# A change to a kernel

A Trainium2 kernel in Tile. Each change is traced through the code before it is run; then its result is given, and at the end why.

## The inputs

From the reference program:

~~~python
D_MODEL = 1024
BATCH = 1
SEQ = 2048
DEPTH = 1
CTX_LEN = 256
GRID_W = 64
D_FOURIER = 512
N_FOURIER_GROUPS = 4
FOURIER_GROUP = D_FOURIER // N_FOURIER_GROUPS
D_RET = 512
N_RET_HEADS = 4
RET_HEAD_DIM = D_RET // N_RET_HEADS
D_MIX = D_FOURIER + D_RET
IN_SPLITS = (D_FOURIER, 2 * D_FOURIER, 2 * D_FOURIER + D_RET,
             2 * D_FOURIER + 2 * D_RET, 2 * D_FOURIER + 3 * D_RET)
D_IN = 2 * D_FOURIER + 4 * D_RET
RET_CHUNK = 128
ROPE_BASE = 10000.0
QK_SCALE = RET_HEAD_DIM ** -0.5
EPS = 1e-6
kernel_name = "hymba_fnet_retnet_prefix_dit_block"
_drawn_inputs = setup_inputs
def setup_inputs(seed: int = 0) -> dict:
    key = jax.random.key(seed)
    ks = jax.random.split(key, 16)
    n = jax.random.normal
    base_gamma = 1.0 - 2.0 ** (-5.0 - np.arange(N_RET_HEADS, dtype=np.float32))
    base_logit = jnp.asarray(np.log(base_gamma / (1.0 - base_gamma)), jnp.float32)
    return {
        "x": n(ks[0], (BATCH, SEQ, D_MODEL), jnp.float32),
        "c": n(ks[1], (BATCH, D_MODEL), jnp.float32),
        "ctx": n(ks[2], (BATCH, CTX_LEN, D_MODEL), jnp.float32),
        "c_ctx": n(ks[3], (D_MODEL,), jnp.float32),
        "w_ada": n(ks[4], (DEPTH, D_MODEL, 3 * D_MODEL), jnp.float32) * (0.5 * D_MODEL ** -0.5),
        "b_ada": n(ks[5], (DEPTH, 3 * D_MODEL), jnp.float32) * 0.01,
        "g_pre": 1.0 + 0.02 * n(ks[6], (DEPTH, D_MODEL), jnp.float32),
        "g_post": 1.0 + 0.02 * n(ks[7], (DEPTH, D_MODEL), jnp.float32),
        "w_in": n(ks[8], (DEPTH, D_MODEL, D_IN), jnp.float32) * D_MODEL ** -0.5,
        "w_fourier": n(ks[9], (DEPTH, N_FOURIER_GROUPS, FOURIER_GROUP, FOURIER_GROUP), jnp.float32) * FOURIER_GROUP ** -0.5,
        "decay_logit": base_logit[None, None, :] + 0.05 * n(ks[10], (DEPTH, 2, N_RET_HEADS), jnp.float32),
        "ret_gn_gain": 1.0 + 0.02 * n(ks[11], (DEPTH, D_RET), jnp.float32),
        "w_out": n(ks[12], (DEPTH, D_MIX, D_MODEL), jnp.float32) * D_MIX ** -0.5,
    }
def setup_inputs(seed=0):
    import zlib
    import numpy as np
    out = dict(_drawn_inputs(seed))
    spreads = {}
    factors = {'b_ada': 4.183, 'g_pre': 5.489, 'g_post': 8.0, 'ret_gn_gain': 8.0}
    for name, (base, spread) in spreads.items():
        noise = np.random.default_rng([zlib.crc32(name.encode()), seed]).standard_normal(out[name].shape)
        drawn = base * np.exp(spread * noise) if base else spread * noise
        out[name] = __import__('jax').numpy.asarray(drawn.astype(out[name].dtype))
    for name, factor in factors.items():
        out[name] = (out[name] * factor).astype(out[name].dtype)
    return out
~~~

## The kernel

This version passes the check below. Parts that the changes do not touch are left out, as marked.

~~~python
import math
from contextlib import ExitStack
import numpy as np
import concourse.bass as bass
import concourse.tile as tile
from concourse import mybir
from concourse._compat import with_exitstack
F32 = mybir.dt.float32
F32R = mybir.dt.float32r
AF = mybir.ActivationFunctionType
ALU = mybir.AluOpType
P = 128
DM = 1024
SEQ = 2048
CTX = 256
KT = DM // P
NH = 4
NCH = SEQ // P
NT = SEQ // 256
# ... lines 20 to 25 left out
def hymba_kernel(ctx: ExitStack, tc: tile.TileContext, a: dict, out: bass.AP):
    nc = tc.nc
    cst = ctx.enter_context(tc.tile_pool(name="cst", bufs=1))
    units = ctx.enter_context(tc.tile_pool(name="units", bufs=20))
    w4 = ctx.enter_context(tc.tile_pool(name="w4", bufs=4))
# ... lines 31 to 35 left out
    drm = ctx.enter_context(tc.tile_pool(name="drm", bufs=1, space=bass.MemoryType.DRAM))
    def unit(shape, dt, name):
        return units.tile(shape, dt, tag="unit", name=name)
    def wk(shape, name, dt=F32):
        return w2.tile(shape, dt, tag="w2", name=name)
    def ps(name, shape=(P, 512)):
        return psp.tile(list(shape), F32, tag="ps", name=name)
    def lo_of(dst, src, hi):
        nc.vector.tensor_tensor(out=dst, in0=src, in1=hi.bitcast(F32), op=ALU.subtract)
# ... lines 45 to 50 left out
    b2_col, gp_col, c_col, gn_col, sel = (vec[:, 0:16].rearrange("p (k s) -> p k s", s=2),
# ... lines 52 to 58 left out
    def rsqrt(dst, src, n, scale):
        t = sml.tile([P, 8], F32, tag="rs", name="rs")
        nc.gpsimd.tensor_scalar(out=t[:, :n], in0=src, scalar1=scale, scalar2=EPS,
                                op0=ALU.mult, op1=ALU.add)
# ... lines 63 to 69 left out
    def x_load_k(t):
        xks = []
        for b in range(2):
            xks.append(w4.tile([P, DM], F32, tag="w4", name="xk"))
# ... lines 74 to 89 left out
    def x_norm_mul(xt, rstd):
        pr = prs.pop(0)
        nc.vector.tensor_tensor(out=xt, in0=xt, in1=pr.unsqueeze(1).to_broadcast([P, KT, 256]),
                                op=ALU.mult)
    def mod(xt, kt, which, on_act=False):
        z, sc, sh = xt[:, kt, :], scal[kt][:, which:which + 1], shift[kt][:, which:which + 1]
        if on_act:
            nc.scalar.activation(z, z, AF.Identity, scale=sc, bias=sh)
        else:
            nc.vector.tensor_scalar(out=z, in0=z, scalar1=sc, scalar2=sh,
                                    op0=ALU.mult, op1=ALU.add)
    def h_split(xt, nm, part=None, hl=None):
        if hl is None:
            hl = (unit([P, KT, 256], F32R, "hhi" + nm), unit([P, KT, 256], F32R, "hlo" + nm))
        ks = slice(None) if part is None else part
        nc.scalar.copy(hl[0][:, ks, :], xt[:, ks, :])
        lo_of(hl[1][:, ks, :], xt[:, ks, :], hl[0][:, ks, :])
        return hl
    def w_units(nm):
        return [unit([P, 2, 2, 512], F32R, f"{nm}{u}") for u in range(4)]
    def w_split(wu, kt, raw, gain=None, eng=nc.vector, part=(0, 1)):
        hi, lo = wu[kt // 2][:, 0, kt % 2, :], wu[kt // 2][:, 1, kt % 2, :]
        if 0 in part:
            if gain is None:
                nc.scalar.copy(hi, raw)
            else:
                nc.scalar.activation(hi, raw, AF.Copy, scale=gain)
        if 1 not in part:
            return
        if gain is None:
            eng.tensor_tensor(out=lo, in0=raw, in1=hi.bitcast(F32), op=ALU.subtract)
        else:
            nc.vector.scalar_tensor_tensor(out=lo, in0=raw, scalar=gain, in1=hi.bitcast(F32),
                                           op0=ALU.mult, op1=ALU.subtract)
    def load_w(nm, src, col, gains=None):
        wu = w_units(nm)
        raws = {}
        def load(u):
            raws[u] = w4.tile([P, 2, 512], F32, tag="w4", name="wraw")
            nc.sync.dma_start(out=raws[u], in_=src[u * 256:(u + 1) * 256, col:col + 512]
                              .rearrange("(k p) n -> p k n", p=P))
        def split(u):
            raw = raws.pop(u)
            for j in range(2):
                kt = 2 * u + j
                w_split(wu, kt, raw[:, j, :], None if gains is None else gains[kt])
# ... lines 136 to 140 left out
        return wu, [lambda i=i: step(i) for i in range(5)]
    def proj_kt(o, hi, lo, tok, wu, kt, first, last):
        whi, wlo = wu[kt // 2][:, 0, kt % 2, :], wu[kt // 2][:, 1, kt % 2, :]
        mm(o, hi[:, kt, tok], whi, start=first, stop=False)
        mm(o, hi[:, kt, tok], wlo, start=False, stop=False)
        mm(o, lo[:, kt, tok], whi, start=False, stop=last)
    def proj(o, hi, lo, tok, wu):
        for kt in range(KT):
            proj_kt(o, hi, lo, tok, wu, kt, kt == 0, kt == KT - 1)
# ... lines 150 to 155 left out
    def rotary(src, cs):
        ra = wk([P, NH, P], "ka")
        rb = wk([P, NH, 2, 64], "kb")
        s4 = src.rearrange("p (h a f) -> p h a f", h=NH, a=2)
        tt(ra.rearrange("p h (a f) -> p (h a) f", a=2), src.rearrange("p (h f) -> p h f", f=64),
           cs[:, 0, :].unsqueeze(1).to_broadcast([P, 2 * NH, 64]), ALU.mult)
        tt(rb, s4[:, :, ::-1, :], cs[:, 1:3, :].unsqueeze(1).to_broadcast([P, NH, 2, 64]),
           ALU.mult)
# ... lines 164 to 166 left out
    def k_decays(kr):
        kf = wk([P, NH, P], "kf")
        kb = wk([P, NH, P], "kb")
        nc.gpsimd.tensor_tensor(out=kf, in0=kr, in1=hb(KF), op=ALU.mult)
        nc.gpsimd.tensor_tensor(out=kb, in0=kr, in1=hb(KB), op=ALU.mult)
# ... lines 172 to 178 left out
    def scan(dst, prev, add, off):
        for h in range(NH):
            part = add(h) if callable(add) else add[:, h * P:(h + 1) * P]
            nc.vector.scalar_tensor_tensor(
                out=dst[:, h, :], in0=prev[:, h, :], scalar=CD[:, off + h:off + h + 1],
                in1=part, op0=ALU.mult, op1=ALU.add)
    def kv_operands(kr, v):
        ks = [wk([P, NH, P], n, F32R) for n in ("khi", "klo")]
        nc.scalar.copy(ks[0], kr)
        lo_of(ks[1], kr, ks[0])
        vs = []
        for j in range(2):
            hs = slice(2 * j, 2 * j + 2)
            hi, lo = (wk([P, 2, 2, P], n, F32R) for n in ("vhi", "vlo"))
            t = wk([P, 2, 2, P], "vd")
            for i, d in enumerate((KF, KB)):
                nc.gpsimd.tensor_tensor(out=t[:, :, i, :], in0=v[:, hs, :],
                                        in1=d[:, hs].unsqueeze(2).to_broadcast([P, 2, P]),
                                        op=ALU.mult)
            nc.scalar.copy(hi, t)
            lo_of(lo, t, hi)
            vs.append((hi, lo))
        return ks, vs
    def kv_both(ks, vs):
        pkv = [ps("pkv") for _ in range(2)]
        for h in range(NH):
            dst = pkv[h // 2][:, h % 2 * 256:h % 2 * 256 + 256]
            hi, lo = (t[:, h % 2] for t in vs[h // 2])
            mm(dst, ks[0][:, h, :], hi, start=True, stop=False)
            mm(dst, ks[0][:, h, :], lo, start=False, stop=False)
# ... lines 209 to 214 left out
    gp_ = nc.gpsimd
# ... lines 216 to 223 left out
    def x0_load(i, src):
        for q in range(0, KT, 4):
            nc.sync.dma_start(out=xt0[i][:, q:q + 4], in_=src[:, q:q + 4])
    def x0_sq(i, q, on_dve=False):
# ... lines 228 to 230 left out
        if on_dve:
            tt(o, x, x, ALU.mult)
# ... lines 233 to 237 left out
    def x0_sum(i, n=1):
# ... lines 239 to 245 left out
        nc.scalar.activation(ssum, p1, AF.Identity, scale=1.0 / DM, bias=eps)
        nc.gpsimd.tensor_tensor(out=rstd, in0=ssum, in1=mhalf[:, :2], op=ALU.pow)
        return rstd
    def x0_rows(rstd):
# ... lines 250 to 253 left out
        rb.append(pr)
    def x0_copy(i):
        r = wk([P, 256], "prs")
        nc.scalar.copy(r, rb[i])
# ... lines 258 to 263 left out
    def load_raw(kt, behind=None):
        raws[kt] = w4.tile([P, 2, 512], F32, tag="w4", name="wraw")
        if behind is not None:
            nc.gpsimd.tensor_copy(raws[kt][:, 0, 0:1], behind)
        nc.sync.dma_start(out=raws[kt], in_=a["w_in"][kt * P:(kt + 1) * P, 1536:2560]
# ... lines 269 to 274 left out
    def ada_rows(kt):
# ... lines 276 to 282 left out
        nc.scalar.copy(arows[kt], pg)
    def ada_cols(kt):
# ... lines 285 to 288 left out
        nc.vector.tensor_scalar(out=m[:, :, 1], in0=pm[:, 1, :], scalar1=gp_col[:, kt:kt + 1],
                                scalar2=gb[:, kt:kt + 1], op0=ALU.mult, op1=ALU.add)
        nc.vector.tensor_scalar(out=m[:, :, 0], in0=pm[:, 0, :],
                                scalar1=b2_col[:, kt, 0:1], scalar2=None, op0=ALU.add)
    def w_hi(kt, js=(0, 1)):
        for j in js:
            wu = (wk_u, wv_u)[j]
            nc.scalar.copy(wu[kt // 2][:, 0, kt % 2, :], raws[kt][:, j, :])
    def w_lo(kt, eng, js=(0, 1)):
        raw = raws[kt]
        for j in js:
            wu = (wk_u, wv_u)[j]
            hi, lo = wu[kt // 2][:, 0, kt % 2, :], wu[kt // 2][:, 1, kt % 2, :]
            eng.tensor_tensor(out=lo, in0=raw[:, j, :], in1=hi.bitcast(F32), op=ALU.subtract)
    def mod_z(i, kt):
        z = xt0[i][:, kt, :]
        nc.vector.scalar_tensor_tensor(out=z, in0=z, scalar=m_all[kt][:, 1 - i, 1:2], in1=rb[i],
                                       op0=ALU.mult, op1=ALU.mult)
# ... lines 307 to 312 left out
    def mod_lo(i, kt):
        z, sh = xt0[i][:, kt, :], m_all[kt][:, 1 - i, 0:1]
        hi, lo = hl0[i][0][:, kt, :].bitcast(F32), hl0[i][1][:, kt, :]
        nc.vector.scalar_tensor_tensor(out=lo, in0=z, scalar=sh, in1=hi, op0=ALU.add,
                                       op1=ALU.subtract)
    def first_mm(i, kt, js=(0, 1)):
        hi, lo = hl0[i]
        for wu, acc in [((wk_u, pk), (wv_u, pv))[j] for j in js]:
            for b in range(2):
                proj_kt(acc[2 * i + b], hi, lo, slice(b * P, (b + 1) * P), wu, kt,
# ... lines 323 to 334 left out
    def log_decay():
        nc.vector.scalar_tensor_tensor(out=e, in0=dl, scalar=-1.0, in1=dl, op0=ALU.mult,
# ... lines 337 to 340 left out
        gp_.tensor_tensor(out=z, in0=z, in1=e, op=ALU.mult)
        gp_.tensor_tensor(out=z2, in0=z, in1=z, op=ALU.mult)
        gp_.memset(hp, 1.0 / 15.0)
        for d in (13, 11, 9, 7, 5, 3, 1):
            gp_.tensor_tensor(out=hp, in0=hp, in1=z2, op=ALU.mult)
            gp_.tensor_scalar(out=hp, in0=hp, scalar1=1.0 / d, scalar2=None, op0=ALU.add)
    def log_decay_2():
        gp_.tensor_tensor(out=hp, in0=hp, in1=z, op=ALU.mult)
        gp_.tensor_scalar(out=hp, in0=hp, scalar1=-2.0, scalar2=None, op0=ALU.mult)
        gp_.tensor_scalar(out=lg, in0=dl, scalar1=0.0, scalar2=None, op0=ALU.min)
        gp_.tensor_tensor(out=lg, in0=lg, in1=hp, op=ALU.add)
        gp_.tensor_scalar(out=CD, in0=lg, scalar1=float(P), scalar2=None, op0=ALU.mult)
        for d, i, g, b in ((KF, 0, 0, 0.0), (KB, 1, 1, 0.0), (QF, 2, 0, LNQ), (QB, 3, 1, LNQ)):
            gp_.tensor_scalar(out=d, in0=lg[:, g * NH:(g + 1) * NH], scalar1=cidx[:, i:i + 1],
                              scalar2=b, op0=ALU.mult, op1=ALU.add)
    def silu_c():
        nc.vector.memset(csil32, 0.0)
        nc.scalar.activation(csil, c_col.rearrange("p (v k) -> p v k", v=2), AF.Exp, scale=-1.0)
        nc.vector.tensor_scalar(out=csil, in0=csil, scalar1=1.0, scalar2=None, op0=ALU.add)
        nc.vector.reciprocal(csil, csil)
        tt(csil, csil, c_col.rearrange("p (v k) -> p v k", v=2), ALU.mult)
        nc.vector.tensor_copy(csil32[:, :, 0:2], csil.rearrange("p v k -> p k v"))
    wk_u, wv_u = w_units("wk"), w_units("wv")
    hl0 = [[unit([P, KT, 256], F32R, f"h{n}{i}") for n in ("hi", "lo")] for i in range(2)]
# ... lines 365 to 369 left out
    d_h = [drm.tile([P, KT, 256], F32, name=f"d_h{t}") for t in range(NT)]
    d_hl = {t: drm.tile([P, 2, KT, 256], F32, name=f"d_hl{t}") for t in range(RG, NT)}
    d_wr = drm.tile([4, P, 2, 2, 512], F32, name="d_wr")
    d_st = [drm.tile([P, 4, 512], F32, name=f"d_st{c}") for c in range(NCH)]
    d_rg = [drm.tile([P, 512], F32, name=f"d_rg{c}") for c in range(NCH)]
# ... lines 375 to 381 left out
        for kt in range(KT):
# ... lines 383 to 392 left out
    def ctx_states():
        Sb = st2.tile([P, NH, P], F32, tag="S", name="Sb")
        kb0 = None
        for b in range(2):
            pf, pb = kv_products(*ckv[b])
            Sn = st2.tile([P, NH, P], F32, tag="S", name="Sf")
            if b == 0:
                nc.scalar.copy(flat(Sn), pf)
                kb0 = wk([P, 512], "kb0")
                nc.scalar.copy(kb0, pb)
            else:
                scan(Sn, state["Sf"], pf, 0)
                kb1 = wk([P, NH, P], "kb1")
                nc.scalar.copy(flat(kb1), pb)
# ... lines 407 to 409 left out
    def kv_tail1(c, kr, v, kf, kb):
# ... lines 411 to 414 left out
        nc.scalar.copy(kT, pt)
        nc.sync.dma_start(out=d_st[c][:, 0, :], in_=kT)
    def kv_tail2(c, kr, v, kf, kb):
# ... lines 418 to 424 left out
        for j in range(2):
            nc.scalar.copy(kbs[:, 2 * j:2 * j + 2, :], pkv[j][:, :, 1, :])
        nc.sync.dma_start(out=d_st[c][:, 3, :], in_=flat(kbs))
    bg = []
    FB = [(0, 8), (4, 12), (2, 10), (6, 14), (1, 9), (5, 13), (3, 11), (7, 15)]
    hraw, hcs = {}, {}
    def h_raw(t):
        hraw[t] = []
        for c in FB[t]:
            n = slice(c % 2 * P, c % 2 * P + P)
            for r in range(2):
                hr = wk([P, 4, P], f"hr{t}")
                nc.sync.dma_start(out=hr, in_=d_h[c // 2][:, 4 * r:4 * r + 4, n])
                hraw[t].append(hr)
    def hl_split(dst, x):
        nc.scalar.copy(dst[:, 0], x)
        lo_of(dst[:, 1], x, dst[:, 0])
    def h_comb(t):
        a11, a12, a21, a22 = hraw.pop(t)
        A = hcs[t] = {}
        s1, s2 = wk([P, 4, P], "hs1"), wk([P, 4, P], "hs2")
        for n in ("A11", "A12", "S2"):
            A[n] = w4.tile([P, 2, 4, P], F32R, tag="w4", name=n)
        for n in ("S1", "S3"):
            u = unit([P, 2, 2, 4, P], F32R, n)
            A[n], A["A22" if n == "S1" else "S4"] = u[:, 0], u[:, 1]
        hl_split(A["A11"], a11)
        hl_split(A["A12"], a12)
        tt(s1, a21, a22, ALU.add)
        tt(s2, s1, a11, ALU.subtract)
        hl_split(A["S2"], s2)
        hl_split(A["S1"], s1)
        hl_split(A["A22"], a22)
        tt(a21, a11, a21, ALU.subtract)
        hl_split(A["S3"], a21)
        tt(a12, a12, s2, ALU.subtract)
        hl_split(A["S4"], a12)
    Bw = {}
    def b_load(r, g, i):
        raw = w4.tile([P, 2, 512], F32, tag="w4", name="braw")
        row = (4 * r + 2 * i) * P
        nc.sync.dma_start(out=raw, in_=a["w_in"][row:row + 256, 512 * g:512 * g + 512]
                          .rearrange("(k p) n -> p k n", p=P))
        return raw
    def b_split(n, i, raw):
        if i == 0:
            Bw[n] = [unit([P, 2, 2, 512], F32R, f"{n}{j}") for j in range(2)]
        hl_split(Bw[n][i], raw)
    def less(x, n, i):
        for j in range(2):
            tt(x, x, Bw[n][i][:, j].bitcast(F32), ALU.subtract)
# ... lines 476 to 478 left out
    def b_T1():
        for i in range(2):
            x, y = b_load(0, 1, i), b_load(0, 0, i)
            tt(x, x, y, ALU.subtract)
# ... lines 483 to 488 left out
    def b_T3():
        for i in range(2):
            x, y = b_load(1, 1, i), b_load(0, 1, i)
            tt(y, x, y, ALU.subtract)
# ... lines 493 to 500 left out
    d_dec = drm.tile([P, 3, NH, P], F32, name="d_dec")
    def decay_tables():
# ... lines 503 to 505 left out
        for h in range(NH):
            lf, lb = lg[:, h:h + 1], lg[:, NH + h:NH + h + 1]
            for t, i, d, b in zip(tabs_, (0, 2, 3, 1), (lf, lf, lb, lb), (lnq, lnq, lnq, 0.0)):
                nc.scalar.activation(t[:, h, :], idx[:, i, :], AF.Exp, scale=d, bias=b)
        nc.gpsimd.tensor_tensor(out=tabs_[0], in0=tabs_[0], in1=tabs_[3], op=ALU.mult)
        for i in range(3):
            nc.sync.dma_start(out=d_dec[:, i], in_=tabs_[i])
    def v_of(p2, c):
        v = wk([P, NH, P], "v")
        nc.scalar.copy(flat(v), p2)
# ... lines 516 to 523 left out
    def first_tile():
        hi, lo = hl0[1]
        accs(2, pv)
        for b in range(2):
            proj(pv[2 + b], hi, lo, slice(b * P, (b + 1) * P), wv_u)
        for j in range(KT):
            w_split(wr_u, j, wr_raw[j], eng=gp_ if j in (1, 3) else nc.vector,
                    part=(0, 1) if j > 1 else (1,))
            if j in (0, 1, 3, 4):
                b = j // 3
                kv = wk([P, NH, P], "vc" if j in (1, 4) else "kc")
                nc.scalar.copy(flat(kv), (pv if j in (1, 4) else pk)[b])
                if j in (1, 4):
                    ckv[b] = (ckv[b], kv)
                else:
                    ckv.append(kv)
# ... lines 540 to 545 left out
        xk2.append(x_load_k(2))
        p3 = ps("pr")
        def gate(b, kts):
            for kt in kts:
                proj_kt(p3, hi, lo, slice(b * P, (b + 1) * P), wr_u, kt, kt == 0, kt == KT - 1)
# ... lines 551 to 556 left out
        for kt in range(KT):
# ... lines 558 to 571 left out
    C, X = slice(1, 2), slice(0, 1)
# ... lines 573 to 582 left out
    with tc.manual_schedule(engines={ENG.PE, ENG.DVE, ENG.Activation, ENG.Pool, ENG.SP}):
# ... lines 584 to 588 left out
        nc.vector.scalar_tensor_tensor(out=gb, in0=b2_col[:, :, 1], scalar=1.0, in1=gp_col,
                                       op0=ALU.add, op1=ALU.mult)
# ... lines 591 to 626 left out
        for kt in range(1, KT + 1):
# ... lines 628 to 649 left out
            if kt == KT - 3:
                x_load_t(1)
                wr_raw = []
                for j in range(KT):
                    wr_raw.append(wk([P, 512], "wrr"))
                    nc.sync.dma_start(out=wr_raw[j], in_=a["w_in"][j * P:(j + 1) * P, 2560:3072])
                xk1 = x_load_k(1)
                wr_u = w_units("wr")
            if kt == KT - 1:
                log_decay_2()
                for j in range(2):
                    w_split(wr_u, j, wr_raw[j], part=(0,))
        for m in m_all:
            shift.append(m[:, :, 0])
            scal.append(m[:, :, 1])
        h_store(0, xt0[1])
        first_tile()
        x_stats(2, xk2.pop())
    def gate_acc(kt):
        wa = w4.tile([P, DM], F32, tag="w4", name="wag")
        nc.sync.dma_start(out=wa, in_=a["ada_g"][kt * P:(kt + 1) * P, :])
        if kt == 0:
            nc.vector.tensor_scalar(out=GG, in0=wa, scalar1=csil[:, 0, kt:kt + 1], scalar2=None,
                                    op0=ALU.mult)
        else:
            nc.vector.scalar_tensor_tensor(out=GG, in0=wa, scalar=csil[:, 0, kt:kt + 1], in1=GG,
                                           op0=ALU.mult, op1=ALU.add)
    def gate_fin():
        ones = wk([P, P], "ones")
        nc.vector.memset(ones, 1.0)
        for j in range(2):
            js = slice(j * 512, (j + 1) * 512)
            bg_, gp = wk([P, 512], "bg"), wk([P, 512], "gpost")
            nc.sync.dma_start(out=bg_, in_=a["b_gate"][:, js].to_broadcast([P, 512]))
            nc.sync.dma_start(out=gp, in_=a["g_post"][:, js].to_broadcast([P, 512]))
            pg = ps("pg")
            mm(pg, ones, GG[:, js], start=True, stop=True)
            tt(bg_, pg, bg_, ALU.add)
            tt(GG[:, js], bg_, gp, ALU.mult)
    def k_part(c, hi, lo, tok):
        p1 = ps("pk")
        proj(p1, hi, lo, tok, wk_u)
        return kr_of(p1, c)
    def v_part(c, hi, lo, tok):
        p2 = ps("pv")
        proj(p2, hi, lo, tok, wv_u)
        return v_of(p2, c)
    def rg_part(c, hi, lo, tok):
# ... lines 698 to 703 stand in the diff
        hi, lo = hls.pop(t)
        for b in range(2):
            c = 2 * t + b
            tok = slice(b * P, (b + 1) * P)
            kr = k_part(c, hi, lo, tok)
            kv_tail1(*pend[0])
            v = v_part(c, hi, lo, tok)
            kv_tail2(*pend[0])
            pend[:] = [(c, kr, v, *kv_operands(kr, v))]
            if b == 0:
                x_prep(t + 1)
            if b == 1 and t + 2 < NT:
                x_tile(t + 2)
            if t == 3 and b == 0:
                decay_tables()
            if 1 <= t <= 4:
                gate_acc(2 * (t - 1) + b)
# ... lines 721 to 726 stand in the diff
                rg_part(c, hi, lo, tok)
    hi, lo = hls.pop(NT - 1)
    toks = [slice(b * P, (b + 1) * P) for b in range(2)]
    b_T3()
    krs = [k_part(NCH - 2, hi, lo, toks[0])]
    kv_tail1(*pend[0])
    krs.append(k_part(NCH - 1, hi, lo, toks[1]))
    kv_tail2(*pend[0])
    b_plain("B22", 1, 1)
    h_raw(0)
    v = v_part(NCH - 2, hi, lo, toks[0])
    pend[:] = [(NCH - 2, krs[0], v, *kv_operands(krs[0], v))]
    h_comb(0)
    v = v_part(NCH - 1, hi, lo, toks[1])
    b_T4()
    h_raw(1)
    kv_tail1(*pend[0])
    kv_tail2(*pend[0])
    pend[:] = [(NCH - 1, krs[1], v, *kv_operands(krs[1], v))]
    R = [unit([P, 4, 512], F32, f"R{i}") for i in range(4)]
    d_sg = drm.tile([4, P, SEQ], F32, name="d_sg")
    def blk(j):
        return R[j // 4][:, j % 4, :]
    def product(o, A, B, first):
        for kt in range(4):
            whi, wlo = B[kt // 2][:, 0, kt % 2, :], B[kt // 2][:, 1, kt % 2, :]
            for i, (x, w) in enumerate(((0, whi), (0, wlo), (1, whi))):
                mm(o, A[:, x, kt, :], w, start=(first and kt + i == 0),
                   stop=(kt + i == 5), skip_group_check=not first)
    def two(dst, x, y, sign):
        nc.vector.scalar_tensor_tensor(out=dst, in0=x, scalar=2.0, in1=y, op0=ALU.mult,
                                       op1=ALU.add if sign > 0 else ALU.subtract)
    def stt(dst, x, sc, y):
        nc.vector.scalar_tensor_tensor(out=dst, in0=x, scalar=sc, in1=y, op0=ALU.mult,
                                       op1=ALU.add)
    def copy_of(src, n):
        d = wk([P, 512], n)
        nc.scalar.copy(d, src)
        return d
    fgs = {}
    def fg_T(t, b):
        x, c = fgs.pop((t, b)), FB[t][b]
        pt = ps("pfT")
        for g in range(4):
            nc.tensor.transpose(pt[:, g * P:(g + 1) * P], x[:, g * P:(g + 1) * P], ident)
        s_ = wk([P, 4, P], "sgt")
        nc.scalar.activation(s_, pt.rearrange("p (g n) -> p g n", g=4), AF.Silu)
# ... lines 774 to 777 left out
    def f_second(j, c21):
        tt(blk(j + 8), blk(j), c21, ALU.subtract)
        tt(blk(j), blk(j), c21, ALU.add)
    def f_tile(t):
        A, j = hcs.pop(t), FB[t][0]
        X = ps("pX")
        product(X, A["A11"], Bw["B11"], True)
# ... lines 785 to 790 left out
        product(Y, A["A12"], Bw["B21"], True)
# ... lines 792 to 796 left out
        product(X, A["S2"], Bw["T2"], False)
        u2 = copy_of(X, "u2")
        Z = ps("pZ")
        if t == NT - 1:
            rg_prep()
            W = ps("pW")
            product(W, A["A22"], Bw["T4"], True)
            p4 = copy_of(W, "p4")
            product(X, A["S3"], Bw["T3"], False)
# ... lines 806 to 808 left out
            last.update(X=X, Z=Z, A=A, u2=u2)
            return
        h_comb(t + 1)
        product(Z, A["S1"], Bw["T1"], True)
        p5 = copy_of(Z, "p5")
        product(X, A["S3"], Bw["T3"], False)
# ... lines 815 to 817 left out
        product(Z, A["S4"], Bw["B22"], False)
        fg_sum(t, 0, Z, u2)
        product(X, A["A22"], Bw["T4"], False)
# ... lines 821 to 824 left out
    def butterfly(t):
        i = t // 4
        if t % 4 == 1 or t % 4 == 3:
            j = i if t % 4 == 1 else i + 2
            tt(blk(j + 4), blk(j), blk(j + 4), ALU.subtract)
            two(blk(j), blk(j), blk(j + 4), -1)
        if t % 4 == 3:
            tt(blk(i + 2), blk(i), blk(i + 2), ALU.subtract)
            two(blk(i), blk(i), blk(i + 2), -1)
            tt(blk(10 + i), blk(10 + i), blk(14 + i), ALU.subtract)
# ... lines 835 to 838 left out
    def put(u, i, src):
        nc.scalar.copy(u[:, 0, i, :], src)
        eng = nc.gpsimd if i else nc.vector
        eng.tensor_tensor(out=u[:, 1, i, :], in0=src, in1=u[:, 0, i, :].bitcast(F32),
                          op=ALU.subtract)
# ... lines 844 to 850 left out
    def ops_pair(r):
        p0, q0, p1, q1, an = PAIRS[r]
        c_, s_ = math.cos(an), math.sin(an)
        us = ops[r] = [unit([P, 2, 2, 512], F32R, f"op{r}{i}") for i in range(2)]
        ta, tb = wk([P, 512], "ta"), wk([P, 512], "tb")
        nc.scalar.activation(ta, blk(q1), AF.Copy, scale=-s_)
        stt(ta, blk(p1), c_, ta)
        yield
        nc.scalar.activation(tb, blk(p1), AF.Copy, scale=s_)
        stt(tb, blk(q1), c_, tb)
        yield
        for i, op in enumerate((ALU.add, ALU.subtract)):
            for j, (x0, d) in enumerate(((p0, ta), (q0, tb))):
                t = wk([P, 512], "bt")
                tt(t, blk(x0), d, op)
                put(us[i], j, t)
                yield
    def ops_even():
        ops[0] = []
        for j in (2, 0):
            u = unit([P, 2, 2, 512], F32R, f"ope{j}")
            for i in range(2):
                put(u, i, blk(j + i))
            ops[0].append(u)
            yield
# ... lines 876 to 881 left out
    def fold_wf(ccs, wfa):
        weo.append(unit([P, 2, 2, 4, P], F32R, "weo"))
        for i, dst in enumerate((weo[0][:, 0], weo[0][:, 1])):
# ... lines 885 to 887 left out
            nc.scalar.copy(dst[:, 0], p3)
            lo_of(dst[:, 1], p3, dst[:, 0])
    def cls_T(r, g):
        tb, ops_ = tabs[r], ops[r]
        gs = slice(g * P, (g + 1) * P)
        pt = ps("pT")
        q4 = pt.rearrange("p (a n) -> p a n", a=4)
        def acc(dst, terms):
            for i, (u, ub, t) in enumerate(terms):
                mm(dst, u[:, 0, ub, gs], tb[:, 0, t, :], start=(i == 0), stop=False)
                mm(dst, u[:, 0, ub, gs], tb[:, 1, t, :], start=False, stop=False)
                mm(dst, u[:, 1, ub, gs], tb[:, 0, t, :], start=False, stop=(i == 1))
        if r:
            for i in range(2):
                acc(q4[:, i::2, :], [(ops_[i], 0, 2 * i), (ops_[i], 1, 2 * i + 1)])
        else:
            acc(q4[:, 0::3, :], [(ops_[0], 0, 0), (ops_[0], 1, 1)])
            acc(q4[:, 1:3, :], [(ops_[1], 0, 2), (ops_[1], 1, 3)])
        th, tl = wk([P, 512], "Th", F32R), wk([P, 512], "Tl", F32R)
        nc.scalar.copy(th, pt)
        lo_of(tl, pt, th)
        return th, tl
    def cls_y(r, T, g):
        th, tl = T
        pp, pq = ps("pp", (P, 258)), ps("pq", (P, 256))
        n = 256 if r else 258
        for dst, wm, cs in ((pp[:, :n], weo[0][:, 0], slice(0, n)),
                           (pq, weo[0][:, 1], slice(256, 512))):
            mm(dst, wm[:, 0, g, :], th[:, cs], start=True, stop=False)
            mm(dst, wm[:, 0, g, :], tl[:, cs], start=False, stop=False)
            mm(dst, wm[:, 1, g, :], th[:, cs], start=False, stop=True)
        p_sb = wk([P, 258], "p_sb")
        nc.scalar.copy(p_sb[:, :n], pp[:, :n])
        y12 = wk([P, 2, 256], "y12")
        def gate(d, y):
            nc.gpsimd.tensor_tensor(out=d, in0=y, in1=d, op=ALU.mult)
        if r:
            tt(y12[:, 0], p_sb[:, :256], pq, ALU.subtract)
            tt(y12[:, 1], p_sb[:, :256], pq, ALU.add)
            y4 = y12.rearrange("p s (r m) -> p s r m", r=2)
            s4 = sg[g].rearrange("p (m r e) -> p r m e", r=2, e=8)
            gate(s4[:, :, :, r], y4[:, 0])
            gate(s4[:, ::-1, ::-1, 8 - r], y4[:, 1])
        else:
            for i, op in enumerate((ALU.subtract, ALU.add)):
                tt(y12[:, i, 0:128], p_sb[:, 0:128], pq[:, 128:256], op)
                tt(y12[:, i, 128:255], p_sb[:, 129:256], pq[:, 1:128], op)
            s16 = sg[g].rearrange("p (m e) -> p m e", e=16)
            s8 = sg[g].rearrange("p (m e) -> p m e", e=8)
            gate(s16[:, :, 4], y12[:, 0, 0:128])
            gate(s16[:, ::-1, 12], y12[:, 1, 0:128])
# ... lines 939 to 945 stand in the diff
    hx, hq, qts = {}, {}, {}
    def chunk(c):
        return chunks.setdefault(c, Chunk())
    def load_h(p, i):
        if p == NT - 1:
            hq[p, i] = unit([P, 2, 4, 256], F32R, f"hq{p}")
            nc.gpsimd.dma_start(out=hq[p, i], in_=d_hl[p][:, :, 4 * i:4 * i + 4, :])
            return
        hx[p, i] = w4.tile([P, 4, 256], F32, tag="w4", name=f"hx{p}")
        nc.sync.dma_start(out=hx[p, i], in_=d_h[p][:, 4 * i:4 * i + 4, :])
    def split_h(p, i):
        if (p, i) not in hx:
            return
        x = hx.pop((p, i))
        h = hq[p, i] = unit([P, 2, 4, 256], F32R, f"hq{p}")
        nc.scalar.copy(h[:, 0], x)
        lo_of(h[:, 1], x, h[:, 0])
    def load_sd(c):
        ch = chunk(c)
        ch.sd = unit([P, 4, NH, P], F32, f"sd{c}")
        nc.sync.dma_start(out=ch.sd.rearrange("p s h d -> p s (h d)"), in_=d_st[c])
        ch.rg = wk([P, 512], "rgl")
        nc.sync.dma_start(out=ch.rg, in_=d_rg[c])
    def half(o, hl, wu, part):
        for kt in range(4 * part, 4 * part + 4):
            proj_kt(o, hl[:, 0], hl[:, 1], slice(0, P), wu, kt, kt == 0, kt == KT - 1)
    def q_steps(p, rots=None):
        qts[p] = []
        cs = wk([P, 2, 256], "qcs")
        nc.sync.dma_start(out=cs, in_=a["rotq"][p])
        pq = []
        def q(s):
            if s % 2 == 0:
                pq.append(ps("pq"))
            o = pq[s // 2][:, s % 2 * 256:s % 2 * 256 + 256]
            for kt in range(KT):
                h = hq[p, kt // 4]
                whi = wq_u[kt // 2][:, 0, kt % 2, s * P:(s + 1) * P]
                wlo = wq_u[kt // 2][:, 1, kt % 2, s * P:(s + 1) * P]
                mm(o, whi, h[:, 0, kt % 4], start=(kt == 0), stop=False)
                mm(o, wlo, h[:, 0, kt % 4], start=False, stop=False)
                mm(o, whi, h[:, 1, kt % 4], start=False, stop=(kt == KT - 1))
            if s % 2:
                if rots is None:
                    rot_q(s // 2)
                else:
                    rots.append(lambda: rot_q(s // 2))
        def rot_q(j):
            src = pq[j].rearrange("p (a n) -> p a n", a=2)
            m1, m2, qt = (wk([P, 2, 256], n) for n in ("qa", "qb", "qt"))
            tt(m1, src, cs[:, 0, :].unsqueeze(1).to_broadcast([P, 2, 256]), ALU.mult)
            tt(m2, src, cs[:, 1, :].unsqueeze(1).to_broadcast([P, 2, 256]), ALU.mult)
            A, B = slice(0, 64), slice(64, P)
            for e, r in ((0, A), (1, B)):
                for dst, x, y, op in ((A, m1[r, 0], m2[r, 1], ALU.subtract),
                                      (B, m2[r, 0], m1[r, 1], ALU.add)):
                    eng = nc.gpsimd if dst == r else nc.vector
                    eng.tensor_tensor(out=qt[dst, e, :], in0=x, in1=y, op=op)
            qts[p].append(qt)
        return [lambda s=s: q(s) for s in range(4)]
    dec = []
    def retention(c):
# ... lines 1008 to 1012 left out
        if wide:
            qh, ql = wk([P, NH, P], "qh", F32R), wk([P, NH, P], "ql", F32R)
            S2 = unit([P, 2, 2, NH, P], F32R, f"S2{c}")
            nc.scalar.copy(S2[:, 0, 0], sd[:, 2])
            for j in range(2):
                nc.scalar.copy(qh[:, 2 * j:2 * j + 2], qt[j][:, :, tok])
# ... lines 1019 to 1024 left out
        if wide:
            for j in range(2):
                hs = slice(2 * j, 2 * j + 2)
                lo_of(ql[:, hs], qt[j][:, :, tok], qh[:, hs])
            lo_of(S2[:, 1, 0], sd[:, 2], S2[:, 0, 0])
            nc.scalar.copy(S2[:, 0, 1], Sb)
            lo_of(S2[:, 1, 1], Sb, S2[:, 0, 1])
        else:
            qd = [wk([P, NH, P], n) for n in ("qfT", "qbT")]
            for i, dst in enumerate(qd):
                for j in range(2):
                    hs = slice(2 * j, 2 * j + 2)
                    tt(dst[:, hs], qt[j][:, :, tok], dec[1][:, i, hs], ALU.mult)
        mk = wk([P, NH, P], "mk")
        tt(mk, psc.rearrange("p (h n) -> p h n", h=NH), DT, ALU.mult)
        yield
        po = ps("po")
        on = wk([P, NH, P], "on")
# ... lines 1043 to 1057 left out
        if wide:
            nc.scalar.copy(flat(on), po)
            for h in range(NH):
                for i, d in enumerate((QF, QB)):
# ... lines 1062 to 1076 left out
        nc.vector.scalar_tensor_tensor(out=nb, in0=mv[:, :, 0], scalar=-1.0, in1=rs,
                                       op0=ALU.mult, op1=ALU.mult)
        for h in range(NH):
            nc.scalar.activation(on[:, h, :], o3[:, h, :], AF.Identity,
                                 bias=nb[:, h:h + 1], scale=rs[:, h:h + 1])
        nc.gpsimd.tensor_tensor(out=on, in0=on,
                                in1=ch.rg.rearrange("p (h d) -> p h d", h=NH), op=ALU.mult)
# ... lines 1084 to 1089 left out
        nc.scalar.copy(y[:, 0, 4:8, :], p3)
        lo_of(y[:, 1, 4:8, :], p3, y[:, 0, 4:8, :])
# ... lines 1092 to 1095 left out
    def split_yf(c):
        ch = chunks[c]
        nc.scalar.copy(ch.y[:, 0, 0:4, :], ch.yf)
        lo_of(ch.y[:, 1, 0:4, :], ch.yf, ch.y[:, 0, 0:4, :])
    def out_steps(c):
        ch = chunks[c]
        def o(j, part):
            if j == 0 and part == 0:
# ... lines 1104 to 1106 left out
            half(ch.po[j], ch.y, wo_u[j], part)
            if part == 1:
                nc.scalar.activation(ch.t[j], ch.po[j], AF.Square, scale=1.0 / 32.0,
                                     accum_out=ch.ss[:, j:j + 1])
        return [lambda j=j, p_=p_: o(j, p_) for j in range(2) for p_ in range(2)]
    def out_fin(c):
# ... lines 1113 to 1118 left out
        if c == 0:
            xo = w4.tile([P, DM], F32, tag="w4", name="xo")
            nc.sync.dma_start(out=xo, in_=a["x"][0:P, :])
            for j in range(2):
                tt(ch.t[j], ch.po[j], GG[:, j * 512:(j + 1) * 512], ALU.mult)
            for j in range(2):
                js = slice(j * 512, (j + 1) * 512)
                nc.vector.scalar_tensor_tensor(out=xo[:, js], in0=ch.t[j], scalar=r1, in1=xo[:, js],
                                               op0=ALU.mult, op1=ALU.add)
                nc.sync.dma_start(out=out[0:P, js], in_=xo[:, js])
            return
        for j in range(2):
# ... lines 1131 to 1133 left out
            nc.vector.scalar_tensor_tensor(out=ch.t[j], in0=ch.po[j], scalar=r1, in1=GG[:, js],
                                           op0=ALU.mult, op1=ALU.mult)
# ... lines 1136 to 1139 left out
    d_yf = drm.tile([NCH, P, 4, P], F32, name="d_yf")
# ... lines 1141 to 1143 left out
    def w_load(src, col, n=4, first=0):
        raws_ = []
        for u in range(first, first + n):
            raws_.append(w4.tile([P, 2, 512], F32, tag="w4", name="wraw"))
            nc.sync.dma_start(out=raws_[-1], in_=src[u * 256:(u + 1) * 256, col:col + 512]
                              .rearrange("(k p) n -> p k n", p=P))
        return raws_
# ... lines 1151 to 1153 left out
    bg = []
    def pull(n):
        while n > 0 and bg:
            if next(bg[0], 0) == 0:
                bg.pop(0)
            else:
                n -= 1
    def gen(f):
        def w():
            f()
            yield 1
        return w()
    def gen1(g):
        for _ in g:
            yield 1
# ... lines 1169 to 1176 left out
    def rg_prep():
        wr_u[:] = w_units("wr2")
# ... lines 1179 to 1184 left out
    def rg_rest():
        for c in range(NCH - 1, 2 * RG - 1, -1):
            p3 = ps("pr")
            hi, lo = rgh.pop(c)
            for kt in range(KT):
                proj_kt(p3, hi, lo, slice(0, P), wr_u, kt, kt == 0, kt == KT - 1)
                if kt == KT - 1:
                    rg_of(p3, c)
                    if c - 2 >= 2 * RG:
                        rg_load(c - 2)
                if kt % 2:
                    yield 1
    rg_gen = rg_rest()
    def fill(n):
        for _ in range(n):
            next(rg_gen, 0)
    with tc.manual_schedule(engines={ENG.PE}):
        for t in range(NT):
            f_tile(t)
    with tc.manual_schedule(engines={ENG.PE, ENG.DVE, ENG.Activation, ENG.Pool, ENG.SP}):
        X, Z, A = last["X"], last["Z"], last["A"]
        product(Z, A["S1"], Bw["T1"], True)
        p5 = copy_of(Z, "p5")
        product(Z, A["S4"], Bw["B22"], False)
        fg_sum(NT - 1, 1, X, p5)
        fg_sum(NT - 1, 0, Z, last["u2"])
        bg.append(gen1(ops_pair(2)))
        pull(9)
        sg = [unit([P, SEQ], F32, f"sg{g}") for g in range(4)]
        fill(4)
        fg_T(NT - 1, 1)
        fg_T(NT - 1, 0)
        for g in range(4):
            nc.sync.dma_start(out=sg[g], in_=d_sg[g])
        fill(2)
        fold_wf(*wfs)
        fill(2)
        load_tab(1)
        bg.append(gen1(ops_pair(1)))
        def T(k, g):
            return cls_T(order_f[k], g)
        def Y(k, g, t):
            cls_y(order_f[k], t, g)
        pend = []
        for k in range(2):
            for g in range(4):
                pend.append((k, g, T(k, g)))
                if len(pend) > 2:
                    Y(*pend.pop(0))
                fill(3)
                pull(2)
# ... lines 1236 to 1248 stand in the diff
        dec.append(wk([P, NH, P], "DT"))
        dec.append(unit([P, 2, NH, P], F32, "dec"))
        nc.sync.dma_start(out=dec[0], in_=d_dec[:, 0])
        nc.sync.dma_start(out=dec[1], in_=d_dec[:, 1:3])
        load_h(6, 0)
        load_h(6, 1)
# ... lines 1255 to 1262 stand in the diff
            f()
            pull(1)
        pull(9)
        rets[N1] = retention(N1)
        next(rets[N1])
# ... lines 1268 to 1279 stand in the diff
            nc.scalar.copy(y15[:, 0, g, :], src)
            lo_of(y15[:, 1, g, :], src, y15[:, 0, g, :])
        for g in range(4):
            pend.append((3, g, T(3, g)))
            if g:
# ... lines 1285 to 1297 stand in the diff
                rets[N1 - 1] = retention(N1 - 1)
                next(rets[N1 - 1])
                next(rets[N1 - 1])
                spill(0)
                spill(1)
                load_sd(N1 - 2)
                load_h(5, 0)
# ... lines 1305 to 1325 stand in the diff
        co, pq = c + LAG, c // 2 - 1
        if c % 2 and pq >= 0:
            if i > LAG:
                load_h(pq, 1)
            qn[pq] = q_steps(pq)
        if c % 2 == 0 and pq >= 1:
            load_h(pq - 1, 0)
        if c >= 1:
            load_sd(c - 1)
        if c + 1 >= 0:
# ... lines 1336 to 1342 stand in the diff
            plan = ["yf", "P", "A", "F", q[2], q[3], "C", "B", o[0], "B'", "h0", o[1], o[2], o[3]]
        else:
            plan = ["yf", "P", "A", "F", o[0], o[1], "C", "B", "B'", o[2], o[3]]
        if co == 0:
            plan.append("F0")
        for f in plan:
            if callable(f):
                f()
            elif f == "yf":
# ... lines 1352 to 1359 stand in the diff
                if pq >= 1:
                    split_h(pq - 1, 0)
            elif f == "C":
                for _ in rets.pop(c + 1, ()):
                    pass
            elif f == "B-":
                next(rets[c + 1])
            elif c >= 0:
                if f == "P":
                    rets[c] = retention(c)
                next(rets[c])
    MAN = 4
    with tc.manual_schedule(engines={ENG.PE, ENG.DVE, ENG.Activation, ENG.Pool}):
        for i in range(LAG, MAN):
            chunk_step(i)
    with tc.manual_schedule(engines={ENG.PE}):
        for i in range(MAN, NCH + LAG):
            chunk_step(i)
def _tables():
    d = {}
    d["ident"] = np.eye(P)
    m = np.arange(P)[:, None]
    n = np.arange(P)[None, :]
    idx = np.zeros((P, 4, P))
    idx[:, 0] = np.maximum(n - m, 0)
    idx[:, 1] = np.maximum(m - n, 0)
    idx[:, 2] = n + 1
    idx[:, 3] = P - n
    d["idx"] = idx
    d["cidx"] = np.stack([P - 1 - np.arange(P), np.arange(P), np.arange(P) + 1, P - np.arange(P)], 1)
    ph = 2 * np.pi * np.outer(np.arange(P), np.arange(P)) / P
    d["ccs"] = np.stack([np.cos(ph), np.sin(ph)], 1) / 512.0
    inv = (np.float32(10000.0) ** (-np.arange(32, dtype=np.float32) / np.float32(32))).astype(np.float64)
    tok = np.arange(SEQ)
    ar = (tok // 64)[:, None] * inv[None, :]
    ac = (tok % 64)[:, None] * inv[None, :]
    an = np.concatenate([ar, ac], 1)
    cos, sin = np.cos(an), np.sin(an)
    d["rot"] = np.stack([cos, -sin, sin], 1).reshape(NCH, P, 3, 64)
    d["rotq"] = np.stack([np.tile(f.T, (2, 1)) for f in (cos, sin)], 1).reshape(
        P, 2, NT, 256).transpose(2, 0, 1, 3)
    def ang(nn, ll):
        return 2 * np.pi * ((nn[:, None] * ll[None, :]) % SEQ) / SEQ
    n128, m128 = np.arange(P), 16 * np.arange(128)
    tabs = []
    for r in (2, 1, 5):
        cols = []
# ... lines 1407 to 1409 left out
        tabs.append(np.concatenate(cols, 1))
# ... lines 1411 to 1414 left out
    tabs.append(np.concatenate(cols, 1))
    t = np.stack(tabs).astype(np.float32).reshape(4, P, 1, 4, 256)
    hi = (((t.view(np.uint32) + 0x800) >> 12) << 12).view(np.float32)
    d["tabs"] = np.concatenate([hi, t - hi], 2)
    return {k: np.ascontiguousarray(v.astype(np.float32)) for k, v in d.items()}
def _layouts(i):
# ... lines 1421 to 1426 left out
    def col(v):
        return v.reshape(-1, P).T
    b2 = i["b_ada"][0][:2 * DM].reshape(2, KT, P).transpose(2, 1, 0).reshape(P, 2 * KT)
    d["vec"] = np.concatenate([b2, col(i["g_pre"][0]), col(i["c"][0]), col(i["c_ctx"]),
                               col(i["ret_gn_gain"][0]), np.tile(np.eye(32, 2, dtype=np.float32), (4, 1))], 1)
    wa = i["w_ada"][0]
    d["ada_ss"] = wa[:, :2 * DM].reshape(KT, P, 2, KT, P).transpose(3, 1, 2, 0, 4)
    d["ada_g"] = wa[:, 2 * DM:]
# ... lines 1435 to 1438 left out
    w = i["w_in"][0].copy()
    w[:, 1536:2048] = i["w_in"][0][:, 1536 + head.reshape(-1)]
    w[:, 1024:1536] = i["w_in"][0][:, 1024 + head.reshape(2, 2, 2, 64).transpose(0, 2, 1, 3)
                                   .reshape(-1)]
    d["w_in"] = w
    d["wf"] = i["w_fourier"][0].transpose(1, 0, 2).reshape(P, 512)
    d["decay"] = i["decay_logit"].reshape(1, 8)
    d["w_out"] = i["w_out"][0]
# ... lines 1447 to 1462 left out
~~~

## The check

Each version is built for the chip and then run in the instruction-level simulator with its race detector on. The run must end, and the outputs must be finite and agree with the reference within bounds. A version can fail by a data race, a semaphore race, a deadlock, NaN or inf, wrong values, a read of memory that it has not written, or a refusal by the build. The simulator fills memory that was never written with NaN and refuses most reads of bytes that still belong to an earlier tile. Tile gives a tile its slot at its first write; tiles of one tag take their slots in the order in which the code first writes them, while other ready work may be reordered; a deadlock over slots is found when the kernel is built.

## Change 1, to the kernel above

~~~diff
--- before.py
+++ after.py
@@ -698,6 +698,26 @@
         p3 = ps("pr")
         proj(p3, hi, lo, tok, wr_u)
         rg_of(p3, c)
+    d_w = {n: drm.tile([4, P, 2, 2, 512], F32, name=f"d_{n}") for n in ("wq", "wo0", "wo1")}
+    gains = [None] * 4 + [gn_col[:, i:i + 1] for i in range(4)]
+    def w_ahead(n, kt):
+        src, col = {"wq": (a["w_in"], 1024), "wo0": (a["w_out"], 0), "wo1": (a["w_out"], 512)}[n]
+        raw, hi, lo = wk([P, 512], "wa"), wk([P, 512], "wahi", F32R), wk([P, 512], "walo", F32R)
+        nc.sync.dma_start(out=raw, in_=src[kt * P:(kt + 1) * P, col:col + 512])
+        gain = None if n == "wq" else gains[kt]
+        if gain is None:
+            nc.scalar.copy(hi, raw)
+            lo_of(lo, raw, hi)
+        else:
+            nc.scalar.activation(hi, raw, AF.Copy, scale=gain)
+            nc.vector.scalar_tensor_tensor(out=lo, in0=raw, scalar=gain, in1=hi.bitcast(F32),
+                                           op0=ALU.mult, op1=ALU.subtract)
+        for i, x in enumerate((hi, lo)):
+            nc.sync.dma_start(out=d_w[n][kt // 2][:, i, kt % 2, :], in_=x.bitcast(F32))
+    def w_get(n, wu, us=range(4)):
+        for u in us:
+            nc.sync.dma_start(out=wu[u].bitcast(F32), in_=d_w[n][u])
+    ahead = [(n, kt) for n in ("wq", "wo0", "wo1") for kt in range(KT)]
     jobs = {(4, 1): lambda: b_plain("B11", 0, 0), (5, 0): lambda: b_plain("B21", 1, 0),
             (5, 1): b_T1, (6, 1): b_T2}
     for t in range(1, NT - 1):
@@ -721,6 +741,9 @@
             if t == 1 and b == 1:
                 for u in range(4):
                     nc.sync.dma_start(out=d_wr[u], in_=wr_u[u].bitcast(F32))
+            for n, kt in ahead[:2]:
+                w_ahead(n, kt)
+            ahead = ahead[2:]
             if (t, b) in jobs:
                 jobs[t, b]()
             if t < RG:
@@ -939,7 +962,6 @@
             gate(s8[:, 0:129:128, 0], p_sb[:, 128:257:128])
             gate(s8[:, 1:128, 0], y12[:, 0, 128:255])
             gate(s8[:, 129:256, 0][:, ::-1], y12[:, 1, 128:255])
-    gains = [None] * 4 + [gn_col[:, i:i + 1] for i in range(4)]
     chunks = {}
     class Chunk:
         pass
@@ -1236,13 +1258,11 @@
                 if (k, g) == (0, 3):
                     bg.append(gen1(ops_pair(5)))
                     load_tab(2)
+                if (k, g) == (1, 2):
+                    wq_u = w_units("wq")
+                    w_get("wq", wq_u)
         pull(9)
         load_tab(3)
-        raw_q = w_load(a["w_in"], 1024)
-        wq_u = w_units("wq")
-        for kt in range(KT):
-            bg.append(gen(lambda kt=kt: w_split(wq_u, kt, raw_q[kt // 2][:, kt % 2, :],
-                                                eng=gp_ if kt % 2 and kt < 7 else nc.vector)))
         load_h(7, 0)
         load_h(7, 1)
         load_sd(N1)
@@ -1255,8 +1275,9 @@
         for g in range(4):
             pend.append((2, g, T(2, g)))
             Y(*pend.pop(0))
-            pull(3)
-        bg.append(gen1(ops_even()))
+            pull(1)
+            if g == 0:
+                bg.append(gen1(ops_even()))
         for f in q_steps(7):
             if pend:
                 Y(*pend.pop(0))
@@ -1268,12 +1289,8 @@
         split_h(6, 0)
         split_h(6, 1)
         load_sd(N1 - 1)
-        wo_u = [w_units("wo0")]
+        wo_u = [w_units(f"wo{j}") for j in range(2)]
         q2 = q_steps(6)
-        raw_o = w_load(a["w_out"], 0)
-        def wo_split(j, kts, eng=nc.vector, part=(0, 1)):
-            for kt in kts:
-                w_split(wo_u[j], kt, raw_o[kt // 2][:, kt % 2, :], gains[kt], eng, part)
         def y15_split(g):
             y15 = chunks[N1].y
             src = sg[g][:, N1 * P:]
@@ -1285,13 +1302,12 @@
                 Y(*pend.pop(0))
             if g == 0:
                 next(rets[N1])
-                wo_split(0, (0, 1))
+                w_get("wo0", wo_u[0], (0,))
             if g == 1:
+                w_get("wo0", wo_u[0], (1,))
                 q2[0]()
                 next(rets[N1])
-                wo_split(0, (2, 3), part=(0,))
             if g == 2:
-                wo_split(0, (2, 3), part=(1,))
                 next(rets[N1])
                 q2[1]()
             if g == 3:
@@ -1305,21 +1321,20 @@
                 load_h(5, 1)
                 q2[2]()
         Y(*pend.pop(0))
-        wo_split(0, (4, 5))
+        w_get("wo0", wo_u[0], (2,))
         for _ in rets.pop(N1):
             pass
         for g in range(3):
             y15_split(g)
         q2[3]()
         y15_split(3)
-        wo_split(0, (6, 7))
+        w_get("wo0", wo_u[0], (3,))
         split_h(5, 0)
         split_h(5, 1)
         next(rets[N1 - 1])
-        wo_u.append(w_units("wo1"))
-        raw_o = w_load(a["w_out"], 512)
         spill(2)
         spill(3)
+        w_get("wo1", wo_u[1])
     qn = {}
     def chunk_step(i):
         c = N1 - i
@@ -1336,7 +1351,7 @@
             load_yf(c + 1)
         q, o = qn.get(pq), out_steps(co)
         if i == LAG:
-            plan = ["P", "wo1a", o[0], "B-", o[1], "A", "wo1b", q[0], q[1], "B", "C", o[2], "wo1c", "B'", o[3]]
+            plan = ["P", o[0], "B-", o[1], "A", q[0], q[1], "B", "C", o[2], "B'", o[3]]
         elif c % 2 and pq >= 0:
             plan = ["yf", "P", "A", "F", o[0], o[1], "C", "h1", "B", o[2], "B'", q[0], q[1], o[3]]
         elif pq >= 0:
@@ -1352,8 +1367,6 @@
                 split_yf(co)
             elif f[0] == "F":
                 out_fin(co + 1 if f == "F" else co)
-            elif f[:3] == "wo1":
-                wo_split(1, *{"a": ((0, 1), gp_), "b": ((2, 3), gp_), "c": (range(4, KT),)}[f[3]])
             elif f == "h1":
                 split_h(pq, 1)
             elif f == "h0":
~~~

### Trace

**Step 1. Hunks in order.**
- H1, before the main loop: DRAM tiles `d_w` (three of [4,P,2,2,512]); `gains` moves up; `w_ahead` splits one 128-row block through three `wk` tiles (tag "w2") and stores hi and lo; `w_get` loads units; `ahead` holds 24 pairs.
- H2, main loop: two `w_ahead` calls per (t, b).
- H3: the old `gains` line goes.
- H4: `wq_u` is filled by DMA at (k,g)==(1,2); `raw_q` (tag "w4") and eight `w_split` jobs leave `bg`.
- H5: `ops_even` is queued at g == 0 of k = 2, with `pull(1)`.
- H6 to H8: wo0 units arrive by `w_get` at g 0, g 1, after the last `Y`, and after `y15_split(3)`; wo1 comes after the spills.
- H9, H10: `chunk_step` loses "wo1a/b/c".

**Step 2. Does the main loop write every block of `d_w`?**
`for t in range(1, NT - 1)` with NT = 8 gives t = 1..6, twice each: 12 trips of `ahead[:2]` make 24. Trip 1 takes wq 0 and 1; trip 5 takes wo0 0 and 1; trip 12 takes wo1 6 and 7. Each store goes to `d_w[n][kt // 2][:, i, kt % 2, :]` for i = 0, 1, so the four units are covered in both halves. The first `w_get` is traced much later. The DRAM tiles come from a Tile pool, so the read waits on the writes. No unwritten byte is found.

**Step 3. Are the values those of the removed code?**
The old source was `src[u*256:(u+1)*256, col:col+512]` as "(k p) n", with kt = 2u + k; the new rows are `kt * P`, the same. Unit layout [P, hi/lo, kt%2, 512] is what `w_split` wrote through `wu[kt // 2][:, 0, kt % 2, :]`. Columns are 1024 for q, and 0 and 512 for w_out. Gains are None for kt 0..3 and `gn_col` for 4..7, with the same Copy scale and `scalar_tensor_tensor`. `gn_col` is unpacked from `vec` near the top, before the moved line. The values are equal.

**Step 4. Is each new operand legal?**
The split operands are SBUF on ScalarE and VectorE, all starting at partition 0. The loads and stores are issued from SP. The Trainium skill (DMA: Bandwidth & Descriptors) allows a cast only from GpSimd and says that a float32r destination always casts. Both directions use `.bitcast(F32)`, so neither DMA casts. The stored bytes were already produced by F32R outputs. Whether the builder demands that the writer of a float32r matmul operand carry that dtype is not shown: `load_h(7)` uses `nc.gpsimd.dma_start` into F32R instead, and the `wr2` load is left out. The Trainium skill does not say. This remains a risk without a printed line behind it.

**Step 5. Could `wk` or name scope break in the loop?**
Each `w_ahead` makes three 2 KiB tiles: raw ends at lo, hi and lo end at their stores. Nothing in that chain waits on a later tile. `n` and `kt` are rebound in the outer body; printed inner functions that use them bind their own. The number of w2 slots is left out. The main loop carries no printed manual schedule. No cycle appears here.

**Step 6. Unit slots at (1,2). Can `wq_u` block for ever on SP?**
A unit is 8 KiB; there are 20. `ops_pair(5)` is queued at (0,3) and has 6 yields; pulls at (1,0), (1,1), (1,2) make all six, so its units are written before `w_get`. `ops_even` uses only `blk(0..3)`, that is R0, so R1 to R3 can be released.
Live then: R0, sg 4, weo 1, wr2 4, ops[1] 2, ops[5] 2 and perhaps two tabs, about 16. Four wq units then make 20; if one more is held, the fourth waits for T(1,3) or for the rg tail. Fills are 4 + 2 + 2 + 7·3 = 29 by (1,2); the last three come at (1,3). Those PE instructions follow on PE and take nothing from an SP instruction queued behind `w_get`. So the wait ends.

**Step 7. Does the earlier `ops_even` overfill the pool?**
At k = 2, g = 1, live: R0, sg 4, weo, ops[5] 2, tab 1, wq 4, tab3, hq7 2, sd15, dec: 18. `ope2` and `ope0` make 20. It is tight but fits by this count; T(2,3) frees three soon after. Both generators finish by g = 3, before `T(3, 0)` reads `ops[0]`. The order `(2, 0)` is unchanged, so `ops_[0]` is still blocks 2 and 3.

**Step 8. wo0 units.**
`w_units` for both matrices only names tiles; slots come at the DMA. Unit 1 now precedes `q2[0]()` and one retention step, and only SP would be held. Around g = 1: sg 4, weo, wq 4, tab3, dec, ope 2, sd15, S2 of 15, hq6 2, sd14, wo0 2: 20. Later first writes then lean on sd15, S2, tab3 and ope, whose readers on PE are queued without needing SP. Units 2 and 3 land after T(3,3) has released tab3 and ope. All four are requested before `out_steps` reads them.

**Step 9. wo1, now four units before `chunk_step(LAG)`.**
`w_get("wo1", wo_u[1])` follows `spill(2)`, `spill(3)`, which end the reads of sg. Live: wq 4, wo0 4, dec, sd14, sd13, S2 of 14 if that chunk is `wide`, y15, hq5 2 = 14 or 15; wo1 makes 18 or 19. At i = LAG, `load_sd(c - 1)` makes 19 or 20. Then "P" may first write S2 of the next chunk, a 21st. Does that need "B-", which is behind it on ACT? `retention(N1 - 1)` has had three `next` calls, and the printed yield after `mk` places `po` in the third. If its products read S2 and sd there, both slots come back and the count is 18 or 19. The product lines (1043 to 1057) and the condition `wide` are left out, so neither a cycle nor its absence can be shown from print. From step LAG+1 the resident set is that of the passing version.

**Step 10. Removed "wo1" jobs.**
The plan list loses all three strings and the branch `f[:3] == "wo1"` goes with them. The "F" branch still sees only "F" and "F0", and `raw_o`, `wo_split` have no printed remaining user. That closes.

**Step 11. Weighing.**
Values, coverage and order close. What stays open is slot pressure at the first "P" after wo1 (a deadlock if S2 of chunk 14 outlives its third step), and then a builder rule on float32r writers. No printed line turns either into a failure. The riskiest new access is the early `w_get("wq", wq_u)` against 20 units, closed by `fill(3)` and T(1,3) on PE. The forecast is a pass, with deadlock as the leading alternative.

Verdict before the run: it passes the check (chance of passing: 63 in 100).

### Result

The version passed the check.

## Why change 1 passed

A near version deadlocked:

~~~text
DeadlockException: Deadlock detected!
Tile wo03_5518 (needed by I-5522, InstDMACopy from kernel.py::720) is waiting for a slot of tag 'unit' of pool 'units' (bufs=20); all of that tag's slots are held by dec_5212, hq6_5505, hq6_5508, ope0_5320, ope2_5283, sd14_5511, sd15_5207, sg0_4634, sg1_4635, sg2_4636, sg3_4637, tab3_5201, weo_4703, wo00_5515, wo01_5516, wo02_5517, wq0_5140, wq1_5141, wq2_5142, wq3_5143.
If the tiles on a line above must be live at the same time, raise bufs= for their tag or give some of them another tag.
  line 1470, in kernel: nc = _build(arrays)
  line 1464, in _build: with tile.TileContext(nc, schedule_with_timeline_sim=True) as tc:
~~~

From that version to this one:

~~~diff
--- before.py
+++ after.py
@@ -715,9 +715,7 @@
         for i, x in enumerate((hi, lo)):
             nc.sync.dma_start(out=d_w[n][kt // 2][:, i, kt % 2, :], in_=x.bitcast(F32))
-    def w_get(n):
-        wu = w_units(n)
-        for u in range(4):
+    def w_get(n, wu, us=range(4)):
+        for u in us:
             nc.sync.dma_start(out=wu[u].bitcast(F32), in_=d_w[n][u])
-        return wu
     ahead = [(n, kt) for n in ("wq", "wo0", "wo1") for kt in range(KT)]
     jobs = {(4, 1): lambda: b_plain("B11", 0, 0), (5, 0): lambda: b_plain("B21", 1, 0),
@@ -1262,5 +1260,6 @@
                     load_tab(2)
                 if (k, g) == (1, 2):
-                    wq_u = w_get("wq")
+                    wq_u = w_units("wq")
+                    w_get("wq", wq_u)
         pull(9)
         load_tab(3)
@@ -1291,5 +1290,5 @@
         split_h(6, 1)
         load_sd(N1 - 1)
-        wo_u = [w_get("wo0")]
+        wo_u = [w_units(f"wo{j}") for j in range(2)]
         q2 = q_steps(6)
         def y15_split(g):
@@ -1304,5 +1303,7 @@
             if g == 0:
                 next(rets[N1])
+                w_get("wo0", wo_u[0], (0,))
             if g == 1:
+                w_get("wo0", wo_u[0], (1,))
                 q2[0]()
                 next(rets[N1])
@@ -1321,4 +1322,5 @@
                 q2[2]()
         Y(*pend.pop(0))
+        w_get("wo0", wo_u[0], (2,))
         for _ in rets.pop(N1):
             pass
@@ -1327,10 +1329,11 @@
         q2[3]()
         y15_split(3)
+        w_get("wo0", wo_u[0], (3,))
         split_h(5, 0)
         split_h(5, 1)
         next(rets[N1 - 1])
-        wo_u.append(w_get("wo1"))
         spill(2)
         spill(3)
+        w_get("wo1", wo_u[1])
     qn = {}
     def chunk_step(i):
~~~

The near version stopped while loading wo0 into tag "unit" (20 slots). In the near version `wo_u = [w_get("wo0")]` stood before `q2 = q_steps(6)`, so all four units were requested ahead of class 3. The message lists 20 holders: 17 others (wq 4, sg 4, weo, dec, sd14, sd15, hq6 2, ope 2, tab3) and wo00, wo01, wo02; wo03 found none. The message gives the rule: all slots held, one more needed.

`tab3`, `ope0` and `ope2` can go only after the last class-3 transforms, `T(3, g)`. The near order put wo03's DMA on SP ahead of the `qcs` load in `q_steps`. That tile has tag "w2", as `th` in `cls_T` has, and tiles of one tag are first written in code order, so `th` of `T(3, 0)` waits behind it. The `Y` that reads this `th` stands on PE before `T(3, 2)` and `T(3, 3)`, so `tab3` and the `ope` units stay held. By the printed lines that closes the cycle; the message names no other waiter.

Here `w_units` only names tiles. `w_get("wo0", wo_u[0], (0,))` and `(1,)` come after the `qcs` load and bring those 17 to 19. Unit 2 is requested after the class-3 loop and its last `Y`, unit 3 after `y15_split(3)`, when `tab3` and the `ope` units have had their last reads issued; wo1 follows the spills.

On a chip. No chip run of this version is shown, and a pass in the simulator leaves that open.

The trace in hindsight. The forecast was right. Step 8 decided it: "Units 2 and 3 land after T(3,3) has released tab3 and ope". Step 11 closed on a lesser place: it named `w_get("wq", wq_u)` as riskiest, but the near run held all four wq units and stopped at wo03. Step 8's total of 20 includes "S2 of 15", which the holder list does not show; the listed holders give 17, and 19 with two wo0 units. Whether that S2 takes a slot by then rests on left-out lines.

The pass settles steps 4 (float32r loads by DMA), 5 (w2 slots) and 9 (wo1 ahead of the first "P"), each left open on unprinted lines. Step 6 also rested on left-out `rg_load` lines.

To carry over. When weight loads into a shared slot tag move earlier in a manual schedule, count the holders at each load and check that the slots it needs are freed by work that waits on nothing queued behind that load on the same engine.
